# A change to a kernel

A Trainium2 kernel in Tile. Each change is traced through the code before it is run; then its result is given, and at the end why.

## The inputs

From the reference program:

~~~python
D_MODEL = 1024
BATCH = 1
SEQ = 512
DEPTH = 2
CTX_LEN = 256
GRID_W = 64
HEAD_DIM = 64
N_MIXERS = 4
GROUP_W = D_MODEL // N_MIXERS
MIX_HEADS = GROUP_W // HEAD_DIM
D_MIX = N_MIXERS * GROUP_W
D_FF = 2816
N_MOD = 9
ROPE_THETA = 10000.0
EPS = 1e-6
NEG_INF = -1e30
SWA_KV_HEADS = MIX_HEADS // 2
SWA_WINDOW = 128
SWA_BLOCK = 128
DN_CONV = 3
DN_CHUNK = 64
MLA_Q_RANK = D_MODEL // 4
MLA_KV_RANK = D_MODEL // 8
MLA_NOPE = 64
MLA_ROPE = 32
MLA_V = 64
MLA_BLOCK = 128
NA_KR = 8
NA_KC = 16
NA_QC = 16
NA_KSPAN = 2 * NA_QC
IN_SIZES = (GROUP_W, SWA_KV_HEADS * HEAD_DIM, SWA_KV_HEADS * HEAD_DIM,
            3 * GROUP_W, GROUP_W, 2 * MIX_HEADS, 2 * MIX_HEADS,
            MLA_Q_RANK, MLA_KV_RANK, MLA_ROPE,
            GROUP_W, GROUP_W, GROUP_W)
IN_PROJ = sum(IN_SIZES)
kernel_name = 'hybrid_parallel_heads_dit_block'
F32 = jnp.float32
_drawn_inputs = setup_inputs
def setup_inputs(seed: int = 0) -> dict:
    key = jax.random.key(seed)
    ks = iter(jax.random.split(key, 32))
    L, D = DEPTH, D_MODEL
    def nrm(shape, std):
        return std * jax.random.normal(next(ks), shape, F32)
    def gain(shape):
        return 1.0 + nrm(shape, 0.02)
    dt = jnp.exp(jax.random.uniform(next(ks), (L, 2, MIX_HEADS), F32, float(np.log(1e-3)), float(np.log(1e-1))))
    return {
        'x': nrm((BATCH, SEQ, D), 1.0),
        'c': nrm((BATCH, D), 1.0),
        'ctx': nrm((BATCH, CTX_LEN, D), 1.0),
        'c_ctx': nrm((D,), 1.0),
        'ada_w': nrm((L, D, N_MOD * D), 0.5 * D ** -0.5),
        'ada_b': nrm((L, N_MOD * D), 0.01),
        'norm1_g': gain((L, D)),
        'ffn1_wg': nrm((L, D, D_FF), D ** -0.5),
        'ffn1_wu': nrm((L, D, D_FF), D ** -0.5),
        'ffn1_wd': nrm((L, D_FF, D), D_FF ** -0.5),
        'norm2_g': gain((L, D)),
        'w_in': nrm((L, D, IN_PROJ), D ** -0.5),
        'swa_sink': nrm((L, MIX_HEADS), 0.5),
        'dn_conv_w': nrm((L, DN_CONV, 3 * GROUP_W), DN_CONV ** -0.5),
        'dn_a_log': jnp.log(jax.random.uniform(next(ks), (L, 2, MIX_HEADS), F32, 1.0, 16.0)),
        'dn_dt_bias': dt + jnp.log(-jnp.expm1(-dt)),
        'dn_norm_g': gain((L, HEAD_DIM)),
        'mla_q_norm_g': gain((L, MLA_Q_RANK)),
        'mla_w_uq': nrm((L, MLA_Q_RANK, MIX_HEADS * (MLA_NOPE + MLA_ROPE)), MLA_Q_RANK ** -0.5),
        'mla_kv_norm_g': gain((L, MLA_KV_RANK)),
        'mla_w_ukv': nrm((L, MLA_KV_RANK, MIX_HEADS * (MLA_NOPE + MLA_V)), MLA_KV_RANK ** -0.5),
        'na_rpb': nrm((L, MIX_HEADS, 2 * NA_KR - 1, 2 * NA_KC - 1), 0.1),
        'w_out': nrm((L, D_MIX, D), D_MIX ** -0.5),
        'norm3_g': gain((L, D)),
        'ffn2_wg': nrm((L, D, D_FF), D ** -0.5),
        'ffn2_wu': nrm((L, D, D_FF), D ** -0.5),
        'ffn2_wd': nrm((L, D_FF, D), D_FF ** -0.5),
        'final_norm_g': gain((D,)),
    }
def setup_inputs(seed=0):
    import zlib
    import numpy as np
    out = dict(_drawn_inputs(seed))
    spreads = {}
    factors = {'ada_b': 4.887,
     'norm1_g': 8.0,
     'norm2_g': 8.0,
     'swa_sink': 8.0,
     'dn_a_log': 3.386,
     'dn_norm_g': 8.0,
     'mla_q_norm_g': 8.0,
     'mla_w_uq': 2.77,
     'mla_kv_norm_g': 8.0,
     'na_rpb': 34.866,
     'norm3_g': 8.0,
     'final_norm_g': 9.828}
    for name, (base, spread) in spreads.items():
        noise = np.random.default_rng([zlib.crc32(name.encode()), seed]).standard_normal(out[name].shape)
        drawn = base * np.exp(spread * noise) if base else spread * noise
        out[name] = jnp.asarray(drawn.astype(out[name].dtype))
    for name, factor in factors.items():
        out[name] = (out[name] * factor).astype(out[name].dtype)
    return out
~~~

## The kernel

This version passes the check below. Parts that the changes do not touch are left out, as marked.

~~~python
from contextlib import ExitStack
import concourse.bass as bass
import concourse.tile as tile
from concourse import mybir
F32 = mybir.dt.float32
F32R = mybir.dt.float32r
BF16 = mybir.dt.bfloat16
ACTF = mybir.ActivationFunctionType
ALU = mybir.AluOpType
AX = mybir.AxisListType
PSUM = bass.MemoryType.PSUM
D = 1024
KD = 8
TX = 512
TC = 256
FF = 2816
NF = 22
GROUPS = [(0, 6), (6, 12), (12, 17), (17, 22)]
# ... lines 19 to 31 stand in the diff
        self.st = st
        self.ss = {}
        self.rings = ALLB
        self.wn, self.wsets = 0, None
        self.auxr, self.auxn = "r", 0
        self.side_x, self.side_o = "left", "right"
        e = st.enter_context
        self.const = e(tc.tile_pool(name="const", bufs=1))
        self.sm = e(tc.tile_pool(name="sm", bufs=2))
        self.ps = e(tc.tile_pool(name="ps", bufs=1, space=PSUM))
        self.bank = 0
        nc = self.nc
        self.ident = self.const.tile([128, 128], F32, name="ident")
        nc.sync.dma_start(out=self.ident, in_=I["ident"])
        self.ones = self.const.tile([128, 128], F32, name="ones")
        nc.vector.memset(self.ones, 1.0)
        self.mhalf = self.const.tile([128, 1], F32, name="mhalf")
        nc.vector.memset(self.mhalf, -0.5)
        self.gains = self.const.tile([128, 7, KD], F32, name="gains")
        nc.sync.dma_start(out=self.gains, in_=I["gains"])
        self.T = {"A": TX, "C": TC}
        self.mods = [self.const.tile([128, 72, 2], F32, name="mod%d" % l) for l in range(2)]
        self.modAs = [self.const.tile([128, 3, KD, 2], F32, name="modA%d" % l) for l in range(2)]
        self.modGs = [self.const.tile([128, 3, KD, 2], F32, name="modG%d" % l) for l in range(2)]
    def set_layer(self, l):
        self.mod, self.modA, self.modG = self.mods[l], self.modAs[l], self.modGs[l]
    def open_xn(self):
# ... lines 59 to 80 stand in the diff
            tags = tags if left else tags[1:] + tags[:1]
        else:
            tags = tags if left else tags[3:] + tags[:3]
        for t in tags:
            pool.tile([128, w], F32 if t[1] == "r" else F32R, tag=t, name=t)
    def psum(self, shape=(128, 512), name="pt", ring=None):
        if ring is None:
            ring = self.rings[self.bank % len(self.rings)]
            self.bank += 1
        return self.ps.tile(list(shape), F32, tag=ring, name=name, bufs=BANKS[ring])
# ... lines 91 to 93 left out
    def load_x(self):
        for p, src in (("A", "xT"), ("C", "cxT")):
            for k in range(0, KD, 4):
                self.nc.sync.dma_start(out=self.X[p][:, k:k + 4], in_=self.I[src][:, k:k + 4])
    def ada_prep(self):
        nc = self.nc
        raw = self.const.tile([128, KD, 2], F32, name="craw")
        nc.sync.dma_start(out=raw, in_=self.I["cT"])
        self.silc = self.const.tile([128, KD, 32], F32, name="silc")
        nc.vector.memset(self.silc, 0.0)
        nc.scalar.activation(self.silc[:, :, 0:2], raw, ACTF.Silu)
        self.adab = self.const.tile([128, 2, 72], F32, name="adab")
        nc.sync.dma_start(out=self.adab, in_=self.I["adab"])
    def ada(self, l):
# ... lines 108 to 117 stand in the diff
            tp = self.ada_rows(acc)
            src = tp.rearrange("p s (g r) -> p g s r", r=32)[:, :, :, 0:2]
            self.ada_bias(l, 0, src, 4)
# ... lines 121 to 143 stand in the diff
            src = tp.rearrange("p s (g v r) -> p g s v r", g=2, v=2)[:, :, :, :, 0]
            self.ada_bias(l, j * 8, src, 2)
            self.mod_cols(l, j)
# ... lines 147 to 155 stand in the diff
    def ada_bias(self, l, c, src, ng):
        b = self.adab[:, l, c:c + 4 * ng].rearrange("p (g s o) -> p g s o", s=4, o=1).to_broadcast([128, ng, 4, 2])
        dst = self.mods[l][:, c:c + 4 * ng].rearrange("p (g s) r -> p g s r", s=4)
        self.nc.vector.tensor_tensor(dst, src, b, op=ALU.add)
    def mod_cols(self, l, j):
        nc = self.nc
        i = j // 3
        src = self.mods[l][:, j * 8:(j + 1) * 8]
        if j % 3 == 1:
            g = self.gains[:, 3 * l + i].rearrange("p (k o) -> p k o", o=1).to_broadcast([128, KD, 2])
            nc.vector.scalar_tensor_tensor(out=self.modAs[l][:, i], in0=src, scalar=1.0, in1=g, op0=ALU.add, op1=ALU.mult)
        elif j % 3 == 2:
            nc.vector.tensor_scalar(out=self.modGs[l][:, i], in0=src, scalar1=1.0 if i == 1 else 0.5, scalar2=None, op0=ALU.mult)
    def fill(self, n):
        for _ in range(n):
            if next(self.side, self) is self:
                return
    def unit(self, u):
        o, t = UNITS[u]
        return u[0], slice(o, o + t), t
    def units(self, parts, split=True):
        return [u for p in reversed(parts) for u in (("A0", "A1") if p == "A" and split else (p,))]
    def sumsq(self, u, m):
        nc = self.nc
        p, c, t = self.unit(u)
        if m == 0 and c.start == 0:
            self.ss[p] = self.fs.tile([128, self.T[p]], F32, tag="ss" + p, name="ss" + p, bufs=1)
        ss = self.ss[p][:, c]
# ... lines 184 to 190 stand in the diff
        nc = self.nc
        s = self.psum((128, nb), name="nsum", ring=ring)
        for b in range(nb):
            nc.tensor.matmul(s[:, b:b + 1], lhsT=ss[:, b * 128:(b + 1) * 128], rhs=self.ones[:, 0:1])
        r = self.rsqrt(s, [128, nb], dim)
        dg = self.sm.tile([128, nb, 128], F32, tag="dg%d" % nb, name="dg", bufs=1)
# ... lines 197 to 199 left out
        rb = self.psum((128, nb * 128), name="rb", ring=ring)
        nc.tensor.matmul(rb, lhsT=self.ones, rhs=dg.rearrange("p b c -> p (b c)"))
        return rb
    def rsqrt(self, src, shape, dim):
        nc = self.nc
        n = shape[1]
        v = self.sm.tile(shape, F32, tag="rsq_v%d" % n, name="rsv")
        nc.vector.tensor_scalar(out=v, in0=src, scalar1=1.0 / dim, scalar2=EPS, op0=ALU.mult, op1=ALU.add)
        r = self.sm.tile(shape, F32, tag="rsq_r%d" % n, name="rsr")
        nc.gpsimd.tensor_tensor(r, v, self.mhalf.to_broadcast(shape), op=ALU.pow)
        return r
    def norm(self, u, i):
        nc = self.nc
        p, c, t = self.unit(u)
# ... lines 214 to 223 stand in the diff
        nc = self.nc
        if eng == "A":
            nc.scalar.copy(hi, src)
        elif eng == "V":
            nc.vector.tensor_copy(hi, src)
        else:
# ... lines 230 to 235 stand in the diff
        self.nc.sync.dma_start(out=raw[:, :w], in_=ap)
        hi = self.wp.tile([128, self.ww], F32R, tag="wh" + n, name="wh")
# ... lines 238 to 310 stand in the diff
        rb = self.rstd_bc(self.ss["A"][:, c], t // 128, D, NR)
        for k in range(KD):
            x = self.X["A"][:, k, c]
            nc.vector.scalar_tensor_tensor(out=x, in0=x, scalar=self.gains[:, 6, k:k + 1], in1=rb,
                                           op0=ALU.mult, op1=ALU.mult)
            if k % 2:
                nc.sync.dma_start(out=self.O["out"][k - 1:k + 1, :, c].rearrange("k p t -> p k t"), in_=self.X["A"][:, k - 1:k + 1, c])
def pack(inp):
    import numpy as np
    a = {k: np.asarray(v) for k, v in inp.items()}
    L = 2
    c = np.ascontiguousarray
    col = lambda v: v.reshape(v.shape[:-1] + (-1, 128))
# ... lines 324 to 332 left out
    up = np.stack([np.stack([a[f"ffn{i}_wg"], a[f"ffn{i}_wu"]], 1) for i in (1, 2)], 1)
    r["wgu"] = c(up.reshape(L, 2, 2, KD, 128, NF, 128).transpose(0, 1, 5, 4, 2, 3, 6)).reshape(L, 2, NF, 128, 2, 1024)
    dn = np.stack([a["ffn1_wd"], a["ffn2_wd"]], 1)
# ... lines 336 to 339 left out
class Mix:
    def t3(self, name, shape=(128, 768), dt=F32):
# ... lines 342 to 346 left out
    def mix_consts(self):
        nc = self.nc
        I = self.I
# ... lines 350 to 353 left out
        nc.sync.dma_start(out=self.sink, in_=I["sink"])
# ... lines 355 to 362 left out
        self.mlag = self.const.tile([128, 2, 3], F32, name="mlag")
        nc.sync.dma_start(out=self.mlag, in_=I["mlag"])
    def proj(self, l, ch, parts, M=128, perm=False, halves=False):
        wh, wl = self.weight(self.I["win"][l, ch], 1024)
# ... lines 367 to 381 stand in the diff
        for p, t in ps.items():
            o = 0 if p == "A" else TX
            self.nc.scalar.copy(dst[:, o:o + self.T[p]], t[:dst.shape[0]])
    def store(self, l, ch, parts, perm=False, fn=ACTF.Copy):
        u = self.t3("ev")
        for p, ps in self.proj(l, ch, parts, 128, perm).items():
            o = 0 if p == "A" else TX
            self.nc.scalar.activation(u[:, o:o + self.T[p]], ps, fn)
        w = 768 if len(parts) == 2 else TX
        self.nc.sync.dma_start(out=self.ud[ch, :, 0:w], in_=u[:, 0:w])
    def keep(self, ch, rows, w, src):
        nc = self.nc
        r = slice(*rows)
        hi, lo = self.t3("eh", dt=F32R), self.t3("el", dt=F32R)
# ... lines 396 to 411 left out
    def store_pair(self, l, ch, parts, perm=False, rope=False):
        nc = self.nc
        ps = self.proj(l, ch, parts, 128, perm)
        src = {0 if p == "A" else TX: t for p, t in ps.items()}
# ... lines 416 to 426 left out
    def mla_up(self, l, need):
        nc = self.nc
        ud = self.ud
        both = ["A", "C"]
# ... lines 431 to 433 left out
        def normed(chs, parts, dim, gi):
            ww = 768 if "C" in parts else TX
            us = []
# ... lines 437 to 444 left out
            for u in us[1:]:
                sq = self.t3("lsq")
# ... lines 447 to 470 left out
        for g in range(4):
            wh, wl = self.weight(self.I["wukv"][l, :, g * 128:(g + 1) * 128], 128)
            src = {}
# ... lines 474 to 586 left out
    def scores(self, hd, kb):
        nc = self.nc
        tp = self.tp
# ... lines 590 to 601 left out
        if kb is None:
            st = self.psum((128, 2, TC), name="stc")
            for j in range(2):
                mm(st[:, j], 4 + j, TX, 768, True)
            src, n, q0 = st.rearrange("p a c -> p (a c)"), 512, 0
        else:
# ... lines 608 to 610 left out
            st = self.psum((128, n), name="st")
            mm(st, kb, q0 * 128, q1 * 128, not local)
            src = st
            if local:
# ... lines 615 to 618 left out
                if bias is not None:
                    src = tp.tile([128, 512], F32, tag="sb", name="sb", bufs=2)[:, :n]
# ... lines 621 to 667 left out
    def attentions(self, l, need):
        nc = self.nc
        tp = self.tp
# ... lines 671 to 721 left out
        H = [load(0), load(1)]
        for _ in self.row_max(H[0]):
# ... lines 724 to 728 left out
        side = []
# ... lines 730 to 756 left out
def mix_pack(inp, r):
    import numpy as np
    a = {k: np.asarray(v) for k, v in inp.items()}
    L = 2
# ... lines 761 to 765 left out
    chunks = [np.concatenate([w[:, :, 1536:1552], z(16), kr, kr[:, :, sw], z(32)], 2)]
# ... lines 767 to 811 left out
    S = np.zeros((L, 128, 4, 384), np.float32)
    T = np.zeros((L, 128, 4, 384), np.float32)
# ... lines 814 to 830 left out
class DN:
    def dn_const(self, pool, keep):
        nc = self.nc
        I = self.I
# ... lines 835 to 843 left out
    def dn_tokens(self, l, need, dp, dt):
# ... lines 845 to 847 left out
        tok = [dp.tile([128, 6, 256], F32, name=n) for n in ("Kt", "Qt", "Vt")]
        for i in range(6):
            parts = ["A", "C"] if need or i not in (2, 3) else ["A"]
# ... lines 851 to 871 left out
    def dn_gates(self, l, ab, gp, dt):
# ... lines 873 to 875 left out
        S = [128, 6, 8]
# ... lines 877 to 882 left out
        nc.scalar.activation(e, a, ACTF.Exp, scale=-1.0)
# ... lines 884 to 920 left out
    def dn_prep(self, l, need, tok, ab, late, dp, dt):
# ... lines 922 to 946 left out
        for j, T in enumerate((K, Q)):
            n = 6 if j == 0 else nm
            v = dt.tile([128, 24], F32, tag="kv", name="kv")
            for m in range(0, n, 2):
                sq = dt.tile([128, 8, 64], F32, tag="tg", name="sqk", bufs=2)
# ... lines 952 to 978 left out
        def invert(d):
# ... lines 980 to 996 left out
            M = big[:, 0:1024].rearrange("p (i j) -> p i j", i=32)
            nc.vector.transpose(M if d == 0 else M.rearrange("p j c -> p c j"), DC.rearrange("p u c -> p c u"))
            T = big[:, 1024:2048].rearrange("p (i j) -> p i j", i=32)
            nc.vector.memset(T, 0.0)
            nc.vector.memset(T.rearrange("p i j -> p (i j)")[:, 0:1024:33], 1.0)
            for i in range(31):
                yield
                R, C = 31 - i, i + 1
# ... lines 1005 to 1017 left out
    def dn_chain(self, l, need, tok, prep, pc):
        nc = self.nc
        ident = self.ident
        ps = lambda shape, name: self.psum(shape, name, ring="d")
        nm = 6 if need else 4
        K, Q, V = tok
        beta, eg, egn, IB, Tc, A21 = prep
# ... lines 1025 to 1033 left out
        order = [(4, 5, 0, 1, 2, 3), (5, 4, 3, 2, 1, 0)]
        state = [None, None]
        done = {}
        def chain(d):
            for mi in range(6):
# ... lines 1039 to 1087 left out
                B = pc.tile([128, 2, 2, 64], F32, tag="bt", name="B")
                nc.scalar.copy(B, mb[:, 1])
                if outp:
# ... lines 1091 to 1102 left out
                    P = pc.tile([128, 4, 64], F32, tag="P", name="P")
# ... lines 1104 to 1113 left out
                for n in ((0, 1), (1, 0))[d]:
                    S = state[d]
# ... lines 1116 to 1118 left out
                    S1 = pc.tile([128, 2, 64], F32, tag="S%d" % d, name="S", bufs=3)
# ... lines 1120 to 1152 left out
    def dn_out(self, m, Oa, ng, pc):
# ... lines 1154 to 1157 left out
        sq = pc.tile([128, 4, 64], F32, tag="P", name="osq")
# ... lines 1159 to 1170 left out
def dn_pack(inp, r):
    import numpy as np
    a = {k: np.asarray(v) for k, v in inp.items()}
    L = 2
# ... lines 1175 to 1189 left out
    r["dnng"] = c(np.tile(a["dn_norm_g"], (1, 2)).T)
    return r
class Kern(Net, Mix, DN):
    def run(self):
        tc, nc = self.tc, self.nc
        self.xd = {q: tc.dram_tile([128, KD, t], F32, name="xd" + q) for q, t in self.T.items()}
        self.yd = [tc.dram_tile([128, 768], F32, name="yd%d" % k) for k in range(KD)]
        self.ud = tc.dram_tile([UR, 128, 768], F32, name="ud")
        ch = [10, 11, 12, 14, 15, 16, 17] + list(range(UQ, UK))
        self.hl = {c: tc.dram_tile([2, 192 if c < UQ else 96, 768], F32, name="hl%d" % c) for c in ch}
        self.mk = tc.dram_tile([2, 4, 96, 768], F32, name="mk")
        both = ["A", "C"]
        self.mix_consts()
        self.ada_prep()
        for l in range(2):
            need = l == 0
# ... lines 1206 to 1221 stand in the diff
                    def then(u):
                        self.fill(80)
                        self.set_layer(1)
                        self.norm(u, 0)
                    self.second_half(0, both, then)
# ... lines 1227 to 1237 stand in the diff
        nc = self.nc
# ... lines 1239 to 1254 stand in the diff
            x = self.X[p][:, m, c]
            nc.vector.scalar_tensor_tensor(out=x, in0=acc, scalar=self.modG[:, 1, m, r:r + 1], in1=x,
                                           op0=ALU.mult, op1=ALU.add)
            self.sumsq(u, m)
        n1 = NK[l]
        banks = {(p, m): self.psum((128, self.T[p]), "wo", ring) for (p, m), ring in
                 zip([(p, m) for p in parts for m in range(n1)], "ddrrpp")}
        ks = (2, 3, 0, 1, 6, 7, 4, 5)
        for i, k in enumerate(ks):
            wh, wl = self.weight(self.I["woutk%d" % l][k], n1 * 128)
            take(k)
            for p in reversed(parts):
# ... lines 1267 to 1276 left out
        def rest(u, m, wh, wl):
            acc = self.psum((128, self.unit(u)[2]), name="wo")
            for i, k in enumerate(ks):
                c = slice(k * 128, k * 128 + 128)
                mm(acc, u, k, wh[:, c], wl[:, c], i == 0, i == KD - 1)
            close(acc, u, m)
        for m in range(n1, KD - 2):
            w = load(m)
            for p in reversed(parts):
                rest(p, m, *w)
        w = [load(m) for m in (KD - 2, KD - 1)]
        due = None
        for u in self.units(parts):
            for j in range(2):
                rest(u, KD - 2 + j, *w[j])
                if due and j == 0:
# ... lines 1293 to 1299 stand in the diff
        qp = both if need else ["A"]
        sx, so = self.side_x, self.side_o
        pool = lambda st, n, b, side: st.enter_context(tc.tile_pool(name=n, bufs=b, side=side, reuse_waits="tile"))
        part = lambda ch: qp if ch in (10, 11, 14, 15, 20, 21) else both
        def store(ch):
            if ch in self.hl:
                self.store_pair(l, ch, part(ch), perm=ch >= 14, rope=ch < 13)
            else:
                self.store(l, ch, part(ch), perm=14 <= ch < 20, fn=ACTF.Silu if ch >= 20 else ACTF.Copy)
        self.rings = "pr"
        with ExitStack() as keep:
# ... lines 1311 to 1314 left out
            with ExitStack() as sx_st:
# ... lines 1316 to 1320 left out
                with ExitStack() as st:
# ... lines 1322 to 1326 left out
                    ab = dt.tile([128, 6, 16], F32, name="ab")
# ... lines 1328 to 1331 left out
                    tok = self.dn_tokens(l, need, dp, dt)
                    prep, steps = self.dn_prep(l, need, tok, ab, late, dp, dt)
                    todo = [20, 21, 13, 12, 10, 11, 18, 16, 14, 19, 17, 15]
                    def fill(n):
                        for _ in range(n):
                            next(steps, None)
# ... lines 1338 to 1351 left out
                pc = pool(keep, "pc", 2, so)
            self.close_xn()
            self.rings = "p"
            with ExitStack() as st:
# ... lines 1356 to 1359 left out
                nc.gpsimd.dma_start(out=self.masks, in_=self.I["masks"])
                chain = self.dn_chain(l, need, tok, prep, pc)
                att = self.attentions(l, need)
                n = 0.0
                for _ in chain:
                    n += STEPS
                    while n >= 1:
                        n -= 1
                        next(att, None)
                self.auxr = "rd"
                for _ in att:
                    pass
                self.auxr = "r"
# ... lines 1373 to 1379 stand in the diff
def trace(tc, I, O):
    with ExitStack() as st:
        Kern(tc, I, O, st).run()
def pack_all(inputs):
    import numpy as np
# ... lines 1385 to 1391 left out
    return {k: np.ascontiguousarray(r[k]) for k in _INS}
def kernel(**inputs):
    import numpy as np
# ... lines 1395 to 1401 stand in the diff
        trace(tc, I, O)
    r = run_bass_kernel_spmd(nc, [arrays], core_ids=[0])
    out = np.asarray(r.results[0]["out"]).reshape(D, TX)
    return np.ascontiguousarray(out.T).reshape(1, TX, D)
~~~

## The check

Each version is built for the chip and then run in the instruction-level simulator with its race detector on. The run must end, and the outputs must be finite and agree with the reference within bounds. A version can fail by a data race, a semaphore race, a deadlock, NaN or inf, wrong values, a read of memory that it has not written, or a refusal by the build. The simulator fills memory that was never written with NaN and refuses most reads of bytes that still belong to an earlier tile. Tile gives a tile its slot at its first write; tiles of one tag take their slots in the order in which the code first writes them, while other ready work may be reordered; a deadlock over slots is found when the kernel is built.

## Change 1, to the kernel above

~~~diff
--- before.py
+++ after.py
@@ -19,13 +19,23 @@
 EPS = 1e-6
 WB, AB = 6, 5
 AL = 3
-NS, LAG = [0, 2, 2, 2], 2
+LAG = 2
 NR = "r"
 SSV, SSM = ("A1",), 5
+RB, BB, WAIT = 4, 5, 3
 PASSES = {1: [["A0"], ["A1"]], 2: [["C"], ["A0"], ["A1"]]}
+GROUPS2 = [(f, f + 3) for f in range(0, 18, 3)] + [(18, 22)]
+SLOTS = 7
 UNITS = {"A": (0, 512), "A0": (0, 256), "A1": (256, 256), "C": (0, 256)}
 BANKS = {"p": 4, "r": 2, "d": 2}
 ALLB = "ppd"
+class Cols:
+    def __init__(self, tiles):
+        self.tiles = tiles
+    def __getitem__(self, ix):
+        c = ix[1]
+        i = c.start // 512
+        return self.tiles[i][:, c.start - 512 * i:c.stop - 512 * i]
 class Net:
     def __init__(self, tc, I, O, st):
         self.tc, self.nc, self.I, self.O = tc, tc.nc, I, O
@@ -59,22 +69,32 @@
         self.side_x, self.side_o = self.side_o, self.side_x
         self.xnp = self.tc.tile_pool(name="xn", bufs=1, side=self.side_x, reuse_waits="tile")
         p = self.xnp.__enter__()
-        self.XNh, self.XNl = {}, {}
-        for q, t in self.T.items():
-            self.XNh[q] = p.tile([128, KD, t], F32R, name="xnh" + q)
-            self.XNl[q] = p.tile([128, KD, t], F32R, name="xnl" + q)
+        self.XN = {w: [p.tile([128, 4, 2, 384], F32R, name="xn%s%d" % (w, i)) for i in range(2)] for w in "hl"}
+    def xn(self, w, u, k):
+        return self.tok(self.XN[w][k // 4][:, k % 4], u)
+    def tok(self, t, u):
+        return {"A": t[:, :, 0:256], "C": t[:, :, 256:384], "A0": t[:, 0, 0:256], "A1": t[:, 1, 0:256]}[u]
+    def two(self, t, u):
+        return t.rearrange("p (h t) -> p h t", h=2) if len(u) == 1 else t
     def close_xn(self):
         self.xnp.__exit__(None, None, None)
-    def ffn_pools(self, st):
+    def ffn_pools(self, st, both):
         e = lambda n, b, s: st.enter_context(self.tc.tile_pool(name=n, bufs=b, side=s, reuse_waits="tile"))
-        self.weights(e("wp", 3, self.side_x), 1024)
-        self.fs = e("fs", 2, self.side_x)
+        if not both:
+            self.weights(e("wp", 3, self.side_x), 1024)
+            self.fs = e("fs", 2, self.side_x)
+        else:
+            self.wp, self.wblk = e("wp", 1, self.side_x), True
+            self.raws = 0
+            self.fs = e("fs", 2, self.side_x)
         p = e("xp", 1, self.side_o)
         self.X = {q: p.tile([128, KD, t], F32, name="x" + q) for q, t in self.T.items()}
-        self.hp = e("hp", 8, self.side_o)
+        self.hp = e("hp", 4 if both else 8, self.side_o)
+        if both:
+            self.tp7 = e("t7", 1, self.side_o)
         self.wa = e("wa", WB, self.side_o)
     def weights(self, pool, w, sets=None):
-        self.wp, self.ww, self.wsets, self.wn = pool, w, sets, -1
+        self.wp, self.ww, self.wsets, self.wn, self.wblk = pool, w, sets, -1, False
         tags = ["wr", "wh", "wl"] if sets is None else ["w%s%d" % (t, n) for n in range(sets) for t in "rhl"]
         left = self.side_x == "left"
         if sets is None:
@@ -108,10 +128,13 @@
         nc = self.nc
         load = lambda q, t, k, c: q.dma_start(out=t, in_=self.I["ada_w"][l, k * 128:(k + 1) * 128, c:c + 512])
         if l == 0:
-            acc = self.psum(name="adaacc")
+            acc = self.psum(name="adaacc", ring="r")
             for k in range(KD):
                 for g in range(4):
-                    w = self.hp.tile([128, 768], F32, tag=("hh", "hl")[g % 2], name="adaw")[:, :512]
+                    if g == 3:
+                        w = self.wp.tile([128, 1024], F32, tag="wr", name="adaw", bufs=RB)[:, :512]
+                    else:
+                        w = self.hp.tile([128, 768], F32, tag=("hh", "hl")[g % 2], name="adaw")[:, :512]
                     load(nc.sync, w, k, g * 512)
                     nc.tensor.matmul(acc[32 * g:32 * g + 32, :], lhsT=self.silc[:, k], rhs=w,
                                      start=(k == 0), stop=(k == KD - 1), tile_position=(0, 32 * g))
@@ -121,23 +144,25 @@
             self.mod_cols(l, 1)
             yield
         for j in range(2 if l == 0 else 0, 9):
-            acc = [self.wa.tile([128, 512], F32, tag="acc", name="adaacc", bufs=AB) for _ in range(4)]
+            acc = [self.wa.tile([128, 512], F32, tag="acc", name="adaacc", bufs=self.ab) for _ in range(4)]
             for k in range(KD):
                 for g in range(2):
-                    w = self.wa.tile([128, 512], F32, tag="wa", name="adaw")
+                    w = self.wa.tile([128, 512], F32, tag="wa", name="adaw", bufs=self.wb)
                     if l == 0 and j == 2 and k < WB // 2:
-                        nc.gpsimd.tensor_copy(w[:, 0:1], self.XNl["A"][:, KD - 1, 0:1].bitcast(F32))
+                        nc.gpsimd.tensor_copy(w[:, 0:1], self.xn("l", "A1", KD - 1)[:, 0:1].bitcast(F32))
                     load(nc.gpsimd, w, k, j * 1024 + g * 512)
-                    for v in range(2):
-                        t, c = acc[2 * g + v], self.silc[:, k, v:v + 1]
-                        if k == 0:
-                            nc.vector.tensor_scalar(out=t, in0=w, scalar1=c, scalar2=None, op0=ALU.mult)
-                        else:
-                            nc.vector.scalar_tensor_tensor(out=t, in0=w, scalar=c, in1=t, op0=ALU.mult, op1=ALU.add)
+                    t, c = acc[2 * g:2 * g + 2], [self.silc[:, k, v:v + 1] for v in range(2)]
+                    if k == 0:
+                        nc.vector.tensor_scalar(out=t[0], in0=w, scalar1=c[0], scalar2=None, op0=ALU.mult)
+                        nc.scalar.activation(t[1], w, ACTF.Copy, scale=c[1])
+                    else:
+                        nc.vector.scalar_tensor_tensor(out=t[0], in0=w, scalar=c[0], in1=t[0], op0=ALU.mult, op1=ALU.add)
+                        nc.scalar.activation(w, w, ACTF.Copy, scale=c[1])
+                        nc.gpsimd.tensor_tensor(t[1], t[1], w, op=ALU.add)
                 yield
             for _ in range(AL):
                 yield
-            ps = self.psum(name="adasum")
+            ps = self.psum(name="adasum", ring="r")
             for i in range(4):
                 nc.tensor.matmul(ps[32 * i:32 * i + 32], lhsT=self.ones[:, 0:32], rhs=acc[i], tile_position=(0, 32 * i))
             tp = self.ada_rows(ps)
@@ -147,9 +172,9 @@
             yield
     def ada_rows(self, acc):
         nc = self.nc
-        sb = self.fs.tile([128, 768], F32, tag="h32", name="adasb")[:, :512]
+        sb = self.wa.tile([128, 512], F32, tag="wa", name="adasb", bufs=self.wb)
         nc.scalar.copy(sb, acc)
-        tp = self.psum((128, 4, 128), name="adatp")
+        tp = self.psum((128, 4, 128), name="adatp", ring="r")
         for s in range(4):
             nc.tensor.transpose(tp[:, s], sb[:, s * 128:(s + 1) * 128], self.ident)
         return tp
@@ -184,7 +209,7 @@
         if m == 0:
             nc.scalar.activation(ss, self.X[p][:, m, c], ACTF.Square)
         else:
-            sq = self.fs.tile([128, TX], F32, tag="sq", name="sq")[:, :t]
+            sq = self.fs.tile([128, TX], F32, tag="sq", name="sq", bufs=1 if self.wblk else 2)[:, :t]
             nc.scalar.activation(sq, self.X[p][:, m, c], ACTF.Square)
             (nc.vector if u == "A" or (u in SSV and m >= SSM) else nc.gpsimd).tensor_tensor(ss, ss, sq, op=ALU.add)
     def rstd_bc(self, ss, nb, dim, ring=None):
@@ -214,10 +239,14 @@
         r = 0 if p == "A" else 1
         rb = self.rstd_bc(self.ss[p][:, c], t // 128, D, NR)
         for k in range(KD):
-            a = self.fs.tile([128, self.T[p]], F32, tag="nt" + p, name="nt")[:, :t]
+            if self.wblk:
+                a = self.fs.tile([128, 384], F32, tag="u2", name="nt")[:, :t]
+            else:
+                a = self.fs.tile([128, self.T[p]], F32, tag="nt" + p, name="nt")[:, :t]
             nc.vector.scalar_tensor_tensor(out=a, in0=self.X[p][:, k, c], scalar=self.modA[:, i, k, r:r + 1], in1=rb,
                                            op0=ALU.mult, op1=ALU.mult)
-            hi, lo, sh = self.XNh[p][:, k, c], self.XNl[p][:, k, c], self.mod[:, 3 * i * 8 + k, r:r + 1]
+            hi, lo, sh = self.xn("h", u, k), self.xn("l", u, k), self.mod[:, 3 * i * 8 + k, r:r + 1]
+            a = self.two(a, u)
             nc.scalar.activation(hi, a, ACTF.Identity, bias=sh)
             nc.vector.scalar_tensor_tensor(out=lo, in0=a, scalar=sh, in1=hi.bitcast(F32), op0=ALU.add, op1=ALU.subtract)
     def split(self, src, hi, lo, eng="A", leng="V"):
@@ -230,6 +259,14 @@
             nc.gpsimd.tensor_copy(hi, src)
         (nc.vector if leng == "V" else nc.gpsimd).tensor_tensor(lo, src, hi.bitcast(F32), op=ALU.subtract)
     def weight(self, ap, w):
+        if self.wblk:
+            if w <= 512:
+                raw = self.wp.tile([128, 512], F32, tag="wd", name="wd", bufs=2)
+            else:
+                raw = self.wp.tile([128, 1024], F32, tag="wr", name="wr", bufs=RB)
+            self.nc.sync.dma_start(out=raw[:, :w], in_=ap)
+            bs = [self.block(raw[:, c:min(w, c + 512)]) for c in range(0, w, 512)]
+            return Cols([b[0] for b in bs]), Cols([b[1] for b in bs])
         self.wn += 1
         n = "" if self.wsets is None else str(self.wn % self.wsets)
         raw = self.wp.tile([128, self.ww], F32, tag="wr" + n, name="wr")
@@ -238,73 +275,204 @@
         lo = self.wp.tile([128, self.ww], F32R, tag="wl" + n, name="wl")
         self.split(raw[:, :w], hi[:, :w], lo[:, :w])
         return hi, lo
-    def mm3(self, out, wh, wl, xh, xl, start, stop):
-        nc = self.nc
-        nc.tensor.matmul(out, lhsT=wh, rhs=xh, start=start, stop=False)
-        nc.tensor.matmul(out, lhsT=wh, rhs=xl, start=False, stop=False)
-        nc.tensor.matmul(out, lhsT=wl, rhs=xh, start=False, stop=stop)
-    def ffn(self, l, i, parts, fill=0, save=(), then=None, ns=0):
+    def block(self, src):
+        w = src.shape[-1]
+        hi = self.wp.tile([128, 512], F32R, tag="bh", name="wh", bufs=BB)
+        lo = self.wp.tile([128, 512], F32R, tag="bl", name="wl", bufs=BB)
+        self.split(src, hi[:, :w], lo[:, :w])
+        return hi, lo
+    def mm3(self, out, wh, wl, xh, xl, start, stop, more=False):
+        nc = self.nc
+        nc.tensor.matmul(out, lhsT=wh, rhs=xh, start=start, stop=False, skip_group_check=more)
+        nc.tensor.matmul(out, lhsT=wh, rhs=xl, start=False, stop=False, skip_group_check=more)
+        nc.tensor.matmul(out, lhsT=wl, rhs=xh, start=False, stop=stop, skip_group_check=more)
+    def ffn(self, l, i, then, ns):
         nc = self.nc
         fi = 0 if i == 0 else 1
-        gate = self.modG
         up, dn = self.I["wgu"], self.I["wd"]
-        tt = sum(self.T[p] for p in parts)
         for gi, (f0, f1) in enumerate(GROUPS):
             H = []
             for f in range(f0, f1):
                 W = [self.weight(up[l, fi, f, :, j], 1024) for j in range(2)]
-                hh = self.hp.tile([128, 768], F32R, tag="hh", name="hh")
-                hl = self.hp.tile([128, 768], F32R, tag="hl", name="hl")
-                h32 = self.fs.tile([128, 768], F32, tag="h32", name="h32")
-                for p in reversed(parts):
-                    if p == "C":
-                        gu = self.psum((128, 2, TC), name="guC")
-                        ps = [gu[:, 0], gu[:, 1]]
-                    else:
-                        ps = [self.psum(name="gA"), self.psum(name="uA")]
-                    for u in self.units([p], f < ns):
-                        _, c, t = self.unit(u)
-                        for j in range(2):
-                            wh, wl = W[j]
-                            for k in range(KD):
-                                self.mm3(ps[j][:, c], wh[:, k * 128:(k + 1) * 128], wl[:, k * 128:(k + 1) * 128],
-                                         self.XNh[p][:, k, c], self.XNl[p][:, k, c], k == 0, k == KD - 1)
-                    self.fill(fill)
-                    t = self.T[p]
-                    o = 0 if p == "A" else TX
-                    sg = self.fs.tile([128, t], F32, tag="nt" + p, name="sg")
-                    nc.scalar.activation(sg, ps[0], ACTF.Silu)
-                    nc.vector.tensor_tensor(h32[:, o:o + t], sg, ps[1], op=ALU.mult)
-                    self.split(h32[:, o:o + t], hh[:, o:o + t], hl[:, o:o + t], "A")
+                hh = self.hp.tile([128, 768], F32R, tag="hh", name="hh")[:, :TX]
+                hl = self.hp.tile([128, 768], F32R, tag="hl", name="hl")[:, :TX]
+                h32 = self.fs.tile([128, 768], F32, tag="h32", name="h32")[:, :TX]
+                ps = [self.psum(name="gA"), self.psum(name="uA")]
+                for u in self.units(["A"], f < ns):
+                    c = self.unit(u)[1]
+                    for j in range(2):
+                        wh, wl = W[j]
+                        for k in range(KD):
+                            self.mm3(self.two(ps[j][:, c], u), wh[:, k * 128:(k + 1) * 128], wl[:, k * 128:(k + 1) * 128],
+                                     self.xn("h", u, k), self.xn("l", u, k), k == 0, k == KD - 1)
+                sg = self.fs.tile([128, TX], F32, tag="ntA", name="sg")
+                nc.scalar.activation(sg, ps[0], ACTF.Silu)
+                nc.vector.tensor_tensor(h32, sg, ps[1], op=ALU.mult)
+                self.split(h32, hh, hl, "A")
                 H.append((hh, hl))
             nf = f1 - f0
             last = gi == len(GROUPS) - 1
             due = []
-            for us in PASSES[len(parts)] if last else [self.units(parts, False)]:
+            for us in PASSES[1] if last else [["A"]]:
                 for m in range(KD):
                     if due and m >= LAG:
                         then(due.pop(0))
                     wh, wl = self.weight(dn[l, fi, m, :, f0:f1].rearrange("p f c -> p (f c)"), nf * 128)
                     for v in us:
-                        p, cols, t = self.unit(v)
-                        o = cols.start if p == "A" else TX
-                        r = 0 if p == "A" else 1
+                        _, cols, t = self.unit(v)
                         acc = self.psum((128, t), name="dacc")
                         for c in range(nf):
                             hh, hl = H[c]
                             self.mm3(acc, wh[:, c * 128:(c + 1) * 128], wl[:, c * 128:(c + 1) * 128],
-                                     hh[:, o:o + t], hl[:, o:o + t], c == 0, c == nf - 1)
-                        x = self.X[p][:, m, cols]
-                        nc.vector.scalar_tensor_tensor(out=x, in0=acc, scalar=gate[:, i, m, r:r + 1], in1=x,
+                                     hh[:, cols], hl[:, cols], c == 0, c == nf - 1)
+                        x = self.X["A"][:, m, cols]
+                        nc.vector.scalar_tensor_tensor(out=x, in0=acc, scalar=self.modG[:, i, m, 0:1], in1=x,
                                                        op0=ALU.mult, op1=ALU.add)
                         if last:
                             self.sumsq(v, m)
-                            if p in save:
-                                nc.gpsimd.dma_start(out=self.xd[p][:, m, cols], in_=x)
                 if last:
                     due += us
         for u in due:
             then(u)
+    def ffn2(self, l, i, fill, save, then):
+        nc = self.nc
+        fi = 0 if i == 0 else 1
+        up, dn = self.I["wgu"], self.I["wd"]
+        H = {}
+        def hid(f):
+            H[f] = [self.hp.tile([128, 768], F32R, tag=t, name=t).rearrange("p (h t) -> p h t", h=2) for t in ("hh", "hl")]
+            return H[f]
+        W = [self.weight(up[l, fi, 0, :, j], 1024) for j in range(2)]
+        temps = {kk: [self.hp.tile([128, 768], F32, tag=t, name="x" + t).rearrange("p (k c) -> p k c", k=2)
+                      for t in ("hh", "hh", "hl", "hl")] for kk in (0, 2)}
+        hh, hl = hid(0)
+        for u in self.units(["A", "C"]):
+            gu = self.psum((128, 2, TC), name="gu", ring="p")
+            for j in range(2):
+                wh, wl = W[j]
+                for k in range(KD):
+                    self.mm3(self.two(gu[:, j], u), wh[:, k * 128:(k + 1) * 128], wl[:, k * 128:(k + 1) * 128],
+                             self.xn("h", u, k), self.xn("l", u, k), k == 0, k == KD - 1)
+            sg = self.fs.tile([128, 384], F32, tag="sg", name="sg")[:, :TC]
+            h = self.fs.tile([128, 384], F32, tag="s1", name="h")[:, :TC]
+            nc.scalar.activation(sg, gu[:, 0], ACTF.Silu)
+            nc.vector.tensor_tensor(h, sg, gu[:, 1], op=ALU.mult)
+            self.split(self.two(h, u), self.tok(hh, u), self.tok(hl, u))
+        self.sums7(temps)
+        def down(f0, f1, m, us, last):
+            nf = f1 - f0
+            wh, wl = self.weight(dn[l, fi, m, :, f0:f1].rearrange("p f c -> p (f c)"), nf * 128)
+            for v in us:
+                p, cols, t = self.unit(v)
+                r = 0 if p == "A" else 1
+                acc = self.psum((128, t), name="dacc", ring=None if last else "d")
+                for f in range(f0, f1):
+                    c = slice((f - f0) * 128, (f - f0) * 128 + 128)
+                    self.mm3(self.two(acc, v), wh[:, c], wl[:, c], self.tok(H[f][0], v), self.tok(H[f][1], v), f == f0, f == f1 - 1)
+                x = self.X[p][:, m, cols]
+                nc.vector.scalar_tensor_tensor(out=x, in0=acc, scalar=self.modG[:, i, m, r:r + 1], in1=x,
+                                               op0=ALU.mult, op1=ALU.add)
+                if last:
+                    self.sumsq(v, m)
+                    if p in save:
+                        nc.gpsimd.dma_start(out=self.xd[p][:, m, cols], in_=x)
+        order = sorted((SLOTS * (f - 1) + 2 * n, f, n) for f in range(1, NF) for n in range(SLOTS))
+        chunks, tasks, gi = {}, [], 0
+        for t, f, n in order:
+            if n == 0:
+                chunks[f] = self.chunk7(up[l, fi, f], hid, f)
+            next(chunks[f], None)
+            if n == SLOTS - 1 and f == GROUPS2[gi][1] - 1 and f < NF - 1:
+                tasks += [(t + WAIT, *GROUPS2[gi], m) for m in range(KD)]
+                gi += 1
+            if tasks and tasks[0][0] <= t:
+                down(*tasks.pop(0)[1:], ("C", "A"), False)
+            if n % 2 == 0:
+                self.fill(fill)
+        for k in tasks:
+            down(*k[1:], ("C", "A"), False)
+        due = []
+        for us in PASSES[2]:
+            for m in range(KD):
+                if due and m >= LAG:
+                    then(due.pop(0))
+                down(*GROUPS2[-1], m, us, True)
+            due += us
+        for u in due:
+            then(u)
+    def sums7(self, temps):
+        nc = self.nc
+        self.T7 = {w: [self.tp7.tile([128, 4, 384], F32R, name="t%s%d" % (w, n)) for n in range(3)] for w in "hl"}
+        for c in (slice(256, 384), slice(0, 256)):
+            for kk in (0, 2):
+                ks = slice(kk, kk + 2)
+                x12, x22, x11, x21 = [t[:, :, c] for t in temps[kk]]
+                for x, i, j, e in ((x12, 0, 1, nc.vector), (x22, 1, 1, nc.vector), (x11, 0, 0, nc.gpsimd), (x21, 1, 0, nc.gpsimd)):
+                    e.tensor_tensor(x, *[self.XN[w][i][:, ks, j, c].bitcast(F32) for w in "hl"], op=ALU.add)
+                nc.vector.tensor_tensor(x11, x12, x11, op=ALU.subtract)
+                nc.vector.tensor_tensor(x12, x22, x12, op=ALU.subtract)
+                nc.vector.tensor_tensor(x22, x22, x11, op=ALU.subtract)
+                nc.gpsimd.tensor_tensor(x21, x21, x22, op=ALU.subtract)
+                for x, n in ((x22, 1), (x11, 0), (x12, 2)):
+                    self.split(x, *[self.T7[w][n][:, ks, c] for w in "hl"])
+                self.split(x21, *[self.XN[w][0][:, ks, 1, c] for w in "hl"])
+    def chunk7(self, ap, hid, f):
+        nc = self.nc
+        raw = []
+        for j in range(2):
+            t = self.wp.tile([128, 1024], F32, tag="wr", name="wr", bufs=RB)
+            nc.sync.dma_start(out=t, in_=ap[:, j])
+            raw += [t[:, 0:512], t[:, 512:1024]]
+        A11, A12, A21, A22 = raw
+        T = lambda n: [self.T7[w][n] for w in "hl"]
+        B = lambda i, j: [self.XN[w][i][:, :, j] for w in "hl"]
+        s = lambda: self.wp.tile([128, 512], F32, tag="ws", name="ws", bufs=4)
+        small = lambda tag: self.fs.tile([128, 384], F32, tag=tag, name=tag)
+        def product(bank, src, x, first):
+            wh, wl = self.block(src)
+            for k in range(4):
+                c = slice(k * 128, k * 128 + 128)
+                self.mm3(bank, wh[:, c], wl[:, c], x[0][:, k], x[1][:, k], first and k == 0, k == 3, True)
+        add = lambda e, o, a, b, op=ALU.add: e.tensor_tensor(o, a, b, op=op)
+        a = self.psum((128, 384), name="pa", ring="p")
+        product(a, A11, B(0, 0), True)
+        s1 = small("s1")
+        nc.scalar.copy(s1, a)
+        yield
+        b = self.psum((128, 384), name="pb", ring="p")
+        S1, S2 = s(), s()
+        add(nc.gpsimd, S1, A21, A22)
+        add(nc.gpsimd, S2, S1, A11, ALU.subtract)
+        product(b, S2, T(1), True)
+        u2 = small("u2")
+        add(nc.vector, u2, b, s1)
+        yield
+        c = self.psum((128, 384), name="pc", ring="p")
+        product(c, S1, T(0), True)
+        add(nc.gpsimd, S2, A12, S2, ALU.subtract)
+        yield
+        S3 = s()
+        add(nc.gpsimd, S3, A11, A21, ALU.subtract)
+        product(b, S3, T(2), False)
+        u3 = small("u3")
+        add(nc.vector, u3, b, s1)
+        add(nc.vector, u3, c, u3)
+        yield
+        product(a, A12, B(1, 0), False)
+        sg = small("sg")
+        nc.scalar.activation(sg, a, ACTF.Silu)
+        yield
+        product(c, S2, B(1, 1), False)
+        add(nc.vector, u2, c, u2)
+        nc.scalar.activation(u2, u2, ACTF.Silu)
+        hh, hl = hid(f)
+        add(nc.vector, u3, u2, u3, ALU.mult)
+        self.split(u3, hh[:, 1], hl[:, 1])
+        yield
+        product(b, A22, B(0, 1), False)
+        add(nc.vector, s1, b, s1)
+        add(nc.vector, s1, sg, s1, ALU.mult)
+        self.split(s1, hh[:, 0], hl[:, 0])
     def final(self, u):
         nc = self.nc
         _, c, t = self.unit(u)
@@ -367,15 +535,17 @@
         out = {}
         for p in reversed(parts):
             ps = self.psum((128, self.T[p]), name="pj")
-            for u in self.units([p], halves):
+            for u in self.units([p], halves or (perm and p == "A")):
                 c = self.unit(u)[1]
-                o, v = ps[:M, c], lambda a: a[:, c]
                 if perm and p == "A":
-                    o = o.rearrange("p (b r c) -> p b r c", b=4, r=8)
-                    v = lambda a: a.rearrange("p (r b c) -> p b r c", b=4, r=8)
+                    h = int(u[1])
+                    o = ps[:M].rearrange("p (b r c) -> p b r c", b=4, r=8)[:, :, 4 * h:4 * h + 4]
+                    v = lambda a: a.rearrange("p (r b c) -> p b r c", b=4, r=4)
+                else:
+                    o, v = self.two(ps[:M, c], u), lambda a: a
                 for k in range(KD):
                     self.mm3(o, wh[:, k * 128:k * 128 + M], wl[:, k * 128:k * 128 + M],
-                             v(self.XNh[p][:, k]), v(self.XNl[p][:, k]), k == 0, k == KD - 1)
+                             v(self.xn("h", u, k)), v(self.xn("l", u, k)), k == 0, k == KD - 1)
             out[p] = ps
         return out
     def evac(self, ps, dst):
@@ -1206,16 +1376,17 @@
             parts = both if need else ["A"]
             self.open_xn()
             with ExitStack() as st:
-                self.ffn_pools(st)
+                self.ab, self.wb = 4, 3
+                self.ffn_pools(st, True)
                 if l == 0:
                     self.load_x()
                     self.side = self.ada(0)
                     self.fill(1)
                     self.set_layer(0)
-                    for u in self.units(both, NS[0] > 0):
+                    for u in self.units(both):
                         for m in range(KD):
                             self.sumsq(u, m)
-                    for u in self.units(both, NS[0] > 0):
+                    for u in self.units(both):
                         self.norm(u, 0)
                 else:
                     self.side = self.ada(1)
@@ -1227,11 +1398,11 @@
                 def then(u):
                     self.fill(80)
                     self.norm(u, 1)
-                self.ffn(l, 0, both, FILL[0] if l == 0 else 0, parts, then, NS[2 * l])
+                self.ffn2(l, 0, FILL[0] if l == 0 else 0, parts, then)
             self.mixers(l, need)
         self.open_xn()
         with ExitStack() as st:
-            self.ffn_pools(st)
+            self.ffn_pools(st, False)
             self.second_half(1, ["A"], self.final)
         self.close_xn()
     def second_half(self, l, parts, then):
@@ -1239,16 +1410,18 @@
         def take(k):
             for p in parts:
                 o, t = (0, TX) if p == "A" else (TX, TC)
-                y = self.fs.tile([128, 768], F32, tag="h32", name="yl")[:, :t]
+                y = (self.hp.tile([128, 768], F32, tag="hh", name="yl") if self.wblk else
+                     self.fs.tile([128, 768], F32, tag="h32", name="yl"))[:, :t]
                 nc.sync.dma_start(out=y, in_=self.yd[k][:, o:o + t])
-                xh, xl = self.XNh[p][:, k], self.XNl[p][:, k]
                 if p == "A" and k >= 6:
                     y = y.rearrange("p (b r c) -> p b r c", b=4, r=8)
-                    xh, xl = [x.rearrange("p (r b c) -> p b r c", r=8, b=4) for x in (xh, xl)]
-                self.split(y, xh, xl, "A")
+                    for h in range(2):
+                        xh, xl = [self.xn(w, "A%d" % h, k).rearrange("p (r b c) -> p b r c", r=4, b=4) for w in "hl"]
+                        self.split(y[:, :, 4 * h:4 * h + 4], xh, xl, "A")
+                else:
+                    self.split(self.two(y, p), self.xn("h", p, k), self.xn("l", p, k), "A")
         def mm(acc, u, k, wh, wl, first, last):
-            p, c, t = self.unit(u)
-            self.mm3(acc, wh, wl, self.XNh[p][:, k, c], self.XNl[p][:, k, c], first, last)
+            self.mm3(self.two(acc, u), wh, wl, self.xn("h", u, k), self.xn("l", u, k), first, last)
         def close(acc, u, m):
             p, c, t = self.unit(u)
             r = 0 if p == "A" else 1
@@ -1293,7 +1466,10 @@
                     self.norm(due, 2)
             due = u
         self.norm(due, 2)
-        self.ffn(l, 2, parts, FILL[1] if l == 0 else 0, (), then, NS[2 * l + 1])
+        if l == 0:
+            self.ffn2(l, 2, FILL[1], (), then)
+        else:
+            self.ffn(l, 2, then, 2)
     def mixers(self, l, need):
         tc, nc = self.tc, self.nc
         both = ["A", "C"]
@@ -1373,7 +1549,7 @@
         self.rings = ALLB
 STEPS = 1.0
 PREP, NST, LAST = (2, 3), 3, 1
-FILL = (2, 3)
+FILL = (1, 2)
 NK = (3, 6)
 _INS = ["xT", "cxT", "cT", "ada_w", "adab", "gains", "ident", "wgu", "wd", "win", "cs_swa", "cs_mla", "sink",
         "masks", "rpbS", "rpbT", "mlag", "wuq", "wukv", "woutk0", "woutm0", "woutk1", "woutm1", "dn_m", "dn_tri", "dn_neg", "dn_i2", "convw", "dngate", "dnng"]
@@ -1395,7 +1571,7 @@
     import concourse.bacc as bacc
     from concourse.bass_utils import run_bass_kernel_spmd
     arrays = pack_all(inputs)
-    nc = bacc.Bacc("TRN2", target_bir_lowering=False, num_devices=1)
+    nc = bacc.Bacc("TRN2", target_bir_lowering=False, num_devices=1, dynamic_dma_scratch_size=2048)
     I = {k: nc.dram_tensor(k, v.shape, mybir.dt.from_np(v.dtype), kind="ExternalInput").ap() for k, v in arrays.items()}
     O = {"out": nc.dram_tensor("out", (KD, 128, TX), F32, kind="ExternalOutput").ap()}
     with tile.TileContext(nc, schedule_with_timeline_sim=True) as tc:
~~~

### Trace

1. Hunks in order.
 - Constants: `NS` is removed. `RB, BB, WAIT = 4, 5, 3`, `GROUPS2`, `SLOTS = 7` and class `Cols` are added.
 - `open_xn`: XN becomes two tiles [128,4,2,384] per part, with `xn`/`tok`/`two` accessors.
 - `ffn_pools`: a `both` form with tags wr, wd, bh, bl, ws, pool t7 and hp bufs 4.
 - `ada`: accumulators move to PSUM ring "r", ScalarE and GpSimd take half of the accumulation, and `self.ab`/`self.wb` set bufs.
 - `norm`, `weight`, `block`: new tags and widths; `sumsq`: new `bufs`; `mm3`: `more`, passed as `skip_group_check`.
 - `ffn` becomes A only. `ffn2`, `sums7` and `chunk7` are new (seven products).
 - `proj`, `take`, `mm` use the new XN views.
 - `run`: calls `ffn2`, and `FILL = (1, 2)`. The DMA scratch size is set to 2048.

2. Is the seven-product algebra right? `sums7` makes x11 = B12−B11 (T1), x12 = B22−B12 (T3), x22 = B22−T1 (T2) and x21 = B21−T2 (−T4). The last is split into `self.XN[w][0][:, ks, 1, c]`, over B12. In `chunk7`, a = A11·B11 and then + A12·B21, which is gate half 0. b = S2·T2, then + S3·T3, then + A22·(−T4). With s1 this gives up half 0. c = S1·T1, then + (A12−S2)·B22. u2 becomes gate half 1, and u3 = b+s1+c is up half 1. All four outputs match the Winograd form.

3. Does overwriting B12 hurt a reader? Chunk 0 reads the original XN before `sums7` in code, so the overwrite waits for it. `then` rewrites XN only in the last passes, when every chunk has been issued. This is ordered.

4. PSUM: are the 4 banks of ring "p" enough? In schedule units from a chunk's start t0, a lives 0 to 8, b 2 to 12, c 4 to 10; the next chunk starts at 7. At 9 the live ones are b, c, a', b'; at 11 they are b, a', b', c'. Four is the maximum. Each bank holds one group: `first and k == 0` starts it, and later products accumulate with no start. The Trainium skill's PSUM page states that such a matmul adds where the bit is set, and that a synchronised read in mid-group is allowed. `gu` holds two groups, but the j=1 start comes after j=0 is complete, and only bits are cleared.

5. Slots of "hh", 4 bufs: hid(0) plus four temps makes five. The fifth, x22 of kk=2, waits. The kk=0 work on the second `c` depends only on XN and its own tiles, so it can run first and free two slots. No cycle forms. Later, H4 is written at t=31, after the group-0 downs at t=22 to 29; H7 at t=52, after those at 43 to 50. The last four, 18 to 21, fit. wr holds two chunks × 2 = 4; ws at most 3; bh/bl at most 4 held of 5.

6. Shapes: `norm` cuts a 384-wide "u2" tile to t; its units are C, A0 and A1, each 256. In `proj` with perm, the output slice [M,4,4,16] meets v of [128,256] viewed as r=4, b=4, which agrees. `Cols` slices stay inside a 512 block. GpSimd's new operands are all SBUF. VectorE reads one PSUM input per instruction.

7. The ada generator now advances at a different pace. Who writes `modG[:, 0]` before the first `down` reads it? The only printed writer is `mod_cols(l, j)` with j % 3 == 2, which for i=0 is j=2. In `__init__` modGs is allocated with no memset.

8. The generator's nexts for l=0 are counted. `self.fill(1)` in `run` consumes the first part up to the `yield` after `self.mod_cols(l, 1)`. Then j=2: the `yield` inside `for k in range(KD)` gives 8. `for _ in range(AL)` with AL=3 gives 3. Only the 12th next runs adasum, `ada_bias` and `mod_cols(l, 2)`. `norm(u, 0)` needs j=0 and j=1 only, which the first part gave. No other fill is printed between `fill(1)` and `ffn2`.

9. The fills inside `ffn2(0, 0, 1, …)` before the first `down`: `order` holds t = 7(f−1)+2n, and a fill of one follows each even n. Group (0,3) closes at f=2, n=6, t=7+12=19, so `tasks` get threshold 19+3 = 22. Fills with t ≤ 21:
 - f=1 at 0, 4, 8, 12.
 - f=2 at 7, 11, 15, 19.
 - f=3 at 14, 18.
 - f=4 at 21.
 That is 11. At t=22 the item is f=3, n=4. `if tasks and tasks[0][0] <= t: down(...)` stands before `if n % 2 == 0: self.fill(fill)`.

10. So `down(0, 3, 0, ("C", "A"), False)` is traced after 11 nexts. It issues `scalar=self.modG[:, i, m, r:r + 1]` with i=0, m=0, for r=1 and r=0, while the instruction that writes `modGs[0][:, 0]` is traced by the 12th next, after it. Could Tile order it the other way? Dependencies follow the traced order: the read has no earlier writer, and the later write is ordered after the read. With FILL[0] = 2 the twelfth next would have come much earlier; the new value of 1 and the new schedule leave it one short.

11. Does some other line write that tile? The prints of `__init__`, `ada_prep` and `mod_cols` show no other writer. Lines 91 to 93 and 147 to 155 are partly left out or in the diff; what the diff prints there does not write modG. Later uses are fine: m=1 is traced at t=23, after the 12th next; `norm(u, 1)` follows `fill(80)`; the second half's gates come after all of ada(0).

12. Weighing: algebra, banks and slots close. The read of `modG[:, 0, 0]` in the very first `down` comes before its only writer on every schedule, because the order is fixed when traced. The tile holds never-written bytes, so the forecast is a refused read of unwritten memory; NaN in X would be the same fault seen later.

Verdict before the run: it reads memory that it has not written, or goes out of bounds (chance of passing: 6 in 100).

### Result

The version read memory that it had not written, or went out of bounds.

~~~text
RuntimeError: Attempt to read data for sbuf tensor modG0_76 (id: 14) accessed memory that's uninitialized
~~~

## Trying a fix

Steps 8 to 10 found it: the message's `modG0` is the `modGs[0]` tile that the first `down` reads, one next too early. A repair must trace the twelfth next first; moving the fill ahead of `down` does so and leaves `WAIT`, `FILL` and the slot timing alone.

~~~diff
--- before.py
+++ after.py
@@ -386,8 +386,8 @@
                 tasks += [(t + WAIT, *GROUPS2[gi], m) for m in range(KD)]
                 gi += 1
+            if n % 2 == 0:
+                self.fill(fill)
             if tasks and tasks[0][0] <= t:
                 down(*tasks.pop(0)[1:], ("C", "A"), False)
-            if n % 2 == 0:
-                self.fill(fill)
         for k in tasks:
             down(*k[1:], ("C", "A"), False)
~~~

At t=22 the item is f=3, n=4, so its fill now runs before `down` and is the twelfth next: `mod_cols(0, 2)` writes all of `modG[:, 0]` ahead of the read. The margin is exactly zero. Layer 1 has 84 fills of two for the 108 nexts of `ada(1)`, so its gates are ready. The slots of "hh" keep their order. The remaining risk is a fault in the seven products or left-out lines that the stop hid. Chance of passing: 80 in 100.

The patched version gave wrong values.

~~~text
output 0 (1, 512, 1024): relative error 4.627e-01 (under 2e-2 is asked for); farthest at (0, 192, 839): 31.257694244384766 for -11.483939170837402
~~~

### A second try, on top of the first

The first try's fault is gone: no uninitialized read is reported. The one it hid shows: relative error 4.627e-01 against 2e-2, farthest at token 192, column 839. The old `ffn` took `gate = self.modG` on entry; change 1 dropped that, and `down` in `ffn2` looks up `self.modG` at each call. In `second_half(0, both, then)`, `then` runs `self.set_layer(1)`. The last passes are C, A0, A1, and `LAG` is 2, so C's `then` runs in pass A0 before m=2. From there A0's m=2 to 7 and all of A1 take layer 1's gates for layer 0's residual; token 192 and row 6 lie inside. A repair must hold the entry layer's gates while `norm` sees layer 1. The same lookup in `ffn` is harmless: `self.final` sets no layer.

~~~diff
--- before.py
+++ after.py
@@ -340,4 +340,5 @@
         up, dn = self.I["wgu"], self.I["wd"]
         H = {}
+        gate = self.modG
         def hid(f):
             H[f] = [self.hp.tile([128, 768], F32R, tag=t, name=t).rearrange("p (h t) -> p h t", h=2) for t in ("hh", "hl")]
@@ -371,5 +372,5 @@
                     self.mm3(self.two(acc, v), wh[:, c], wl[:, c], self.tok(H[f][0], v), self.tok(H[f][1], v), f == f0, f == f1 - 1)
                 x = self.X[p][:, m, cols]
-                nc.vector.scalar_tensor_tensor(out=x, in0=acc, scalar=self.modG[:, i, m, r:r + 1], in1=x,
+                nc.vector.scalar_tensor_tensor(out=x, in0=acc, scalar=gate[:, i, m, r:r + 1], in1=x,
                                                op0=ALU.mult, op1=ALU.add)
                 if last:
~~~

`gate` is bound before any `then`, so every `down` of layer 0 scales by layer 0's column, while `norm(u, 0)` inside `then` still reads layer 1. No tile, slot or instruction is added, and the program order stays. The seven products, the half-token views and the permuted writes agree when recounted. What remains is a second wrong value in left-out lines or the rounding of the seven products against 2e-2, which seems unlikely. Chance of passing: 91 in 100.

The patched version passed the check.

The pass confirms the two patches together; the first ran alone in the first try, the second was not run alone, and the patched version was not run on a chip. Both cure their faults and keep the change; nothing it set out to do is given up. The first leaves no spare next: a larger `AL` or a smaller `WAIT` would bring the read back, unless the generator were advanced past that write before the first `down` is traced.

## Why change 1 failed

A read needs a write traced before it: the order in which the code is traced fixes the dependency, and a write traced later is ordered after the read. Before the change the first `down` stood behind six values of `f` with two parts each and fills of 2, so 24 nexts against the 12 needed. A chip would be harmed too: the gate would multiply by whatever bytes lay there.

The second fault follows another rule: an attribute is looked up when the line that names it runs, so a callback that rebinds it changes every later call. The operand is fixed at that moment, with a valid, written tile of the wrong layer. No order is broken, so only the comparison with the reference shows it. The local `gate` in the old `ffn` protected these lines.

The trace in hindsight. Steps 8 to 10 decided the first fault; the counts 11 and 12 hold when recounted.

Step 11 is false where it says "Later uses are fine". It checked when the gates are written, but not which layer's tile `self.modG` names after `then` has run. Of the calls of `down` in the last passes of `ffn2(0, 2, ...)`, 14 took the wrong one, and the second try's pass bears this out.

The first result settles step 7's doubt about another writer of the gate. Steps 4 and 5 on slots are borne out: a deadlock over slots is found when the kernel is built, and every version here was built. The pass of the patched version bears out the seven products of step 2 and the views of step 6 as well.

To carry over. When a generator's pace or a consumer's start changes, count its nexts up to the write of each value and compare with the first traced read. When a function is rewritten, check that an attribute which a callback rebinds is still captured beforehand wherever a later line needs the old value.
